# A change to a kernel

A Trainium2 kernel in raw Bass for eight cores. Each change is traced through the code before it is run; then its result is given, and at the end why.

## The inputs

From the reference program:

~~~python
D_MODEL = 1024
BATCH = 4
SEQ = 4096
DEPTH = 1
GRID_W = 64
HEAD_DIM = 64
D_ATTN = D_MODEL // 2
N_Q_HEADS = D_ATTN // HEAD_DIM
N_KV_HEADS = 2
Q_PER_KV = N_Q_HEADS // N_KV_HEADS
D_KV = N_KV_HEADS * HEAD_DIM
Q_BLOCK = 128
ROPE_THETA = 10000.0
AXIS_DIM = HEAD_DIM // 2
N_FREQ = AXIS_DIM // 2
D_LRU = D_MODEL // 2
LRU_BLOCKS = 8
LRU_BLOCK_W = D_LRU // LRU_BLOCKS
LRU_C = 8.0
CONV_W = 4
CONV_PAD = (2, 1)
N_DIR = 2
D_MIX = D_ATTN + D_LRU
D_IN = D_ATTN + 2 * D_KV + 2 * D_LRU
D_FF = 4 * D_MODEL
D_PLE = 256
NORM_EPS = 1e-6
def setup_inputs(seed: int = 0) -> dict:
    key = jax.random.key(seed)
    ks = jax.random.split(key, 24)
    f32 = jnp.float32
    nrm = lambda k, shape, s: jax.random.normal(k, shape, f32) * s
    gain = lambda k, shape: 1.0 + 0.02 * jax.random.normal(k, shape, f32)
    u = jax.random.uniform(ks[12], (DEPTH, N_DIR, D_LRU), f32, 0.9, 0.999)
    a0 = u ** (1.0 / LRU_C)
    lam = jnp.log(a0) - jnp.log1p(-a0)
    return {
        "x": nrm(ks[0], (BATCH, SEQ, D_MODEL), 1.0),
        "p": nrm(ks[1], (DEPTH, BATCH, SEQ, D_PLE), 1.0),
        "mix_norm": gain(ks[2], (DEPTH, D_MODEL)),
        "w_in": nrm(ks[3], (DEPTH, D_MODEL, D_IN), D_MODEL ** -0.5),
        "q_norm": gain(ks[4], (DEPTH, HEAD_DIM)),
        "k_norm": gain(ks[5], (DEPTH, HEAD_DIM)),
        "conv_w": nrm(ks[6], (DEPTH, CONV_W, D_LRU), CONV_W ** -0.5),
        "conv_b": nrm(ks[7], (DEPTH, D_LRU), 0.01),
        "lru_wa": nrm(ks[8], (DEPTH, N_DIR, LRU_BLOCKS, LRU_BLOCK_W, LRU_BLOCK_W), LRU_BLOCK_W ** -0.5),
        "lru_ba": nrm(ks[9], (DEPTH, N_DIR, D_LRU), 0.01),
        "lru_wx": nrm(ks[10], (DEPTH, N_DIR, LRU_BLOCKS, LRU_BLOCK_W, LRU_BLOCK_W), LRU_BLOCK_W ** -0.5),
        "lru_bx": nrm(ks[11], (DEPTH, N_DIR, D_LRU), 0.01),
        "lru_lambda": lam,
        "attn_out_norm": gain(ks[13], (DEPTH, D_ATTN)),
        "lru_out_norm": gain(ks[14], (DEPTH, D_LRU)),
        "w_out": nrm(ks[15], (DEPTH, D_MIX, D_MODEL), D_MIX ** -0.5),
        "mlp_norm": gain(ks[16], (DEPTH, D_MODEL)),
        "w_up": nrm(ks[17], (DEPTH, D_MODEL, D_FF), D_MODEL ** -0.5),
        "w_down": nrm(ks[18], (DEPTH, D_FF, D_MODEL), D_FF ** -0.5),
        "ple_norm": gain(ks[19], (DEPTH, D_MODEL)),
        "w_ple_gate": nrm(ks[20], (DEPTH, D_MODEL, D_MODEL), D_MODEL ** -0.5),
        "w_ple_proj": nrm(ks[21], (DEPTH, D_PLE, D_MODEL), D_PLE ** -0.5),
        "final_norm": gain(ks[22], (D_MODEL,)),
    }
~~~

## The kernel

This version passes the check below. Parts that the changes do not touch are left out, as marked.

~~~python
import numpy as np
import concourse.bass as bass
import concourse.mybir as mybir
from concourse.bass_utils import run_bass_kernel_spmd
F32 = mybir.dt.float32
BF16 = mybir.dt.bfloat16
ALU = mybir.AluOpType
AF = mybir.ActivationFunctionType
AX = mybir.AxisListType
D = 1024
S_FULL = 4096
TOK = 2048
D_IN = 1792
D_FF = 4096
EPS = 1e-6
# ... lines 16 to 18 left out
P_MIX, P_MLP, P_PLE, P_CONV, P_CONVB, P_LBA, P_LBX, P_LAM, P_AG, P_LG, P_FG = 0, 8, 16, 24, 44, 48, 56, 64, 72, 76, 80
M_NB, M_TMP, M_THI, M_TLO, M_HBA, M_HBX, M_HCL = 16, 17, 24, 44, 64, 72, 80
# ... lines 21 to 25 left out
    def v(self, off, dims, p0=0, np_=128):
        return bass.AP(self.ap.tensor, self.ap.offset + p0 * self.pstep + off,
                       [[self.pstep, np_]] + [list(d) for d in dims])
    def c(self, lo, hi, p0=0, np_=128):
        return self.v(lo, [[1, hi - lo]], p0, np_)
    def full(self):
        return self.c(0, self.ncols)
    def rev(self, off, n):
        return self.v(off + n - 1, [[-1, n]])
class Place:
    def __init__(self, nc, at, end):
        self.nc, self.at, self.end = nc, at, end
    def take(self, name, ncols, dt):
        t = T(self.nc, name, ncols, dt, self.at)
        self.at += (ncols * (4 if dt == F32 else 2) + 63) // 64 * 64
        assert self.at <= self.end, (name, self.at, self.end)
        return t
class Count:
    def __init__(self, sem):
        self.sem, self.n = sem, 0
    def on(self, inst):
        inst.then_inc(self.sem, 1)
        self.n += 1
        return self.n
# ... lines 50 to 63 left out
def tail_units(tb):
# ... lines 65 to 72 left out
    us += [("proj", tb, 7), ("gap", 2.5), ("hssq", tb, 2)]
    return us
COST = {"lssq": 2.0, "assq": 0.86, "out": 1.72, "hssq": 1.72, "up": 1.72, "down": 1.72, "pgate": 1.72, "proj": 0.43}
def added(tb, k):
# ... lines 77 to 83 stand in the diff
WINDOWS = [([("lssq", tb_) for tb_ in range(4)], 20, 52), (tail_units(0), 67, 131), (tail_units(1), 131, 195), (THIRD[:CUT], 195, 256)]
SLOTS = [[] for _ in range(PAIRS)]
for us_, lo_, hi_ in WINDOWS:
    costs_ = [u_[1] if u_[0] == "gap" else 0.22 if u_[0] == "hssq" and added(*u_[1:]) else COST[u_[0]] for u_ in us_]
    tot_, sum_ = sum(costs_), 0.0
    for u_, c_ in zip(us_, costs_):
# ... lines 90 to 95 stand in the diff
LAST = (REST[:4] + FOURTH[:1] + REST[4:N_DOWN] + FOURTH[1:5] + REST[N_DOWN:-1] + FOURTH[5:9] + REST[-1:] + FOURTH[9:])
BESIDE = {u_ for s_ in SLOTS for u_ in s_}
UNITS = [u_ for s_ in SLOTS for u_ in s_] + LAST
# ... lines 99 to 106 stand in the diff
        EMPTIED.append((e_, 1 + sum(1 for x_, _ in EMPTIED if x_ == e_)))
        if i_ < len(UNITS) - len(LAST):
            BANK.append(6 + k_ % 2)
        else:
            BANK.append((6, 7, 0, 1, 2, 3)[k_ % 6])
        USE_BEFORE.append(max([j_ for j_ in range(k_) if BANK[j_] == BANK[k_]] + [-1]))
# ... lines 113 to 120 left out
for u_ in UNITS:
    if piece_of(u_) is not None:
        if piece_of(u_) not in PIECES:
# ... lines 124 to 127 left out
def build_program():
    nc = bass.Bass("TRN2", target_bir_lowering=False)
    def din(name, shape):
        return nc.dram_tensor(name, list(shape), F32, kind="ExternalInput").ap()
# ... lines 132 to 134 left out
    ropeC = din("ropeC", [S_FULL, 64])
    ropeS = din("ropeS", [S_FULL, 64])
    gqk = din("gqk", [1, 256])
    prm_d = din("prm", [128, 96])
    wbd_d = din("wbd", [16 * 128, 128])
# ... lines 140 to 145 stand in the diff
    out_v = out_d.rearrange("(c p) n -> p c n", p=128)
    END = 229344
    K = Place(nc, 16512, END)
    identf = K.take("identf", 128, F32)
    identb = K.take("identb", 128, BF16)
    ones = K.take("ones", 128, BF16)
    onef = K.take("onef", 16, F32)
    prm = K.take("prm", 96, F32)
# ... lines 154 to 159 stand in the diff
    WP = K.take("WP", 2048, BF16)
    g0 = K.at
    GX = [K.take(f"GX{i}", TOK, BF16) for i in range(4)]
    pt_at = K.at
# ... lines 164 to 171 left out
    A = Place(nc, r0, END)
    XR = [A.take(f"XR{i}", 4100, BF16) for i in range(4)]
    c0 = A.at
    xT = [None, None, A.take("xT2", 8 * 512, BF16)]
    A.at += 6144
    sqx = A.take("sqx", 8 * 512, BF16)
    xT[0] = A.take("xT0", 8 * 512, BF16)
    xT[1] = A.take("xT1", 8 * 512, BF16)
    winq = A.take("winq", 8 * 768, BF16)
# ... lines 181 to 189 left out
    sstb = [A.take(f"sst{k}", 32, F32) for k in range(2)]
    colS = [A.take(f"colS{k}", 4, F32) for k in range(2)]
    colE = [A.take(f"colE{k}", 4, F32) for k in range(2)]
# ... lines 193 to 202 left out
    C = Place(nc, c0, END)
# ... lines 204 to 208 left out
    for i in range(N_SET):
        at_ = B if i < 2 else C
        if i == 2:
            set_at = C.at
# ... lines 213 to 216 left out
    HF = [C.take(f"HF{i}", 1024, F32) for i in range(2)]
    HB = C.take("HB", 2048, F32)
# ... lines 219 to 224 stand in the diff
    ring = [G.take(f"ring{i}", 4096, BF16) for i in range(N_RING)]
    H = [G.take(f"H{i}", 8 * 512, F32) for i in range(2)]
# ... lines 227 to 242 left out
    def PS(bank, off, dims, p0=0, np_=128):
        st = psf.ap[0][0]
        return bass.AP(psf.tensor, psf.offset + p0 * st + bank * 512 + off, [[st, np_]] + [list(d) for d in dims])
    def PSB(bank, off, dims, p0=0, np_=128):
        st = psb.ap[0][0]
        return bass.AP(psb.tensor, psb.offset + p0 * st + bank * 1024 + off, [[st, np_]] + [list(d) for d in dims])
    def PB(s):
        return PS(PAIR_OF[STEP[s]], 0, [[1, 1024]])
    def FB(u):
        return PS(BANK[USE[u]], 0, [[1, 512]])
    def sem(name):
        return nc.alloc_semaphore(name)
# ... lines 255 to 257 left out
    d_x0, d_xT, d_tab = [sem(f"d_x0{i}") for i in range(2)], [sem(f"d_xT{i}") for i in range(3)], [sem(f"d_tab{i}") for i in range(2)]
    s_const, s_pads, s_lam, s_msc, s_winq, s_winf, s_wing = (sem("s_const"), sem("s_pads"), sem("s_lam"), sem("s_msc"),
                                                             sem("s_winq"), sem("s_winf"), sem("s_wing"))
    q_act, q_dve, q_pool = sem("q_act"), sem("q_dve"), sem("q_pool")
    s_sqx, s_sqp, s_ssq, s_l, s_s, s_cpe, s_col = sem("s_sqx"), sem("s_sqp"), sem("s_ssq"), sem("s_l"), sem("s_s"), sem("s_cpe"), sem("s_col")
    s_tab, s_qkv, s_sq, s_vx, s_ss, s_srt, s_qn, s_qr = (sem("s_tab"), sem("s_qkv"), sem("s_sq"), sem("s_vx"),
                                                         sem("s_ss"), sem("s_srt"), sem("s_qn"), sem("s_qr"))
    s_cp, s_qt, s_qke, s_fm, s_fme = sem("s_cp"), sem("s_qt"), sem("s_qke"), sem("s_fm"), sem("s_fme")
    s_qk, s_exp, s_pv, s_ud, s_ua, s_y0, s_ysq = (sem("s_qk"), sem("s_exp"), sem("s_pv"), sem("s_ud"), sem("s_ua"),
                                                  sem("s_y0"), sem("s_ysq"))
    s_fp, s_fa, s_fd = sem("s_fp"), sem("s_fa"), sem("s_fd")
    s_dg, s_gelu, s_xcb, s_aa, s_mul, s_sqt, s_scan, s_yl, s_ylq, s_rl, s_yln = (
# ... lines 270 to 275 stand in the diff
    s_r, s_yan, s_hb, s_at, s_h2, s_gz, s_h3, s_o = (sem("s_r"), sem("s_yan"), sem("s_hb"), sem("s_at"), sem("s_h2"),
                                                    sem("s_gz"), sem("s_h3"), sem("s_o"))
# ... lines 278 to 283 stand in the diff
        @block.sync
        def _(e):
            def tabs(blk):
                sl, gl = blk % 2, blk * 512
                if blk >= 2:
                    e.wait_ge(s_tab, blk - 1)
                e.dma_start(out=tabC[sl].v(0, [[64, 4], [1, 64]]),
                            in_=ropeC[gl:gl + 512, :].rearrange("(t p) f -> p t f", p=128)).then_inc(d_tab[sl], 16)
                e.dma_start(out=tabS[sl].v(0, [[64, 4], [1, 64]]),
                            in_=ropeS[gl:gl + 512, :].rearrange("(t p) f -> p t f", p=128)).then_inc(d_tab[sl], 16)
            e.dma_start(out=prm.full(), in_=prm_d[:, :]).then_inc(d_prm, 16)
            e.dma_start(out=gq.full(), in_=gqk.partition_broadcast(128)).then_inc(d_prm, 16)
# ... lines 296 to 302 left out
            for c in range(8):
# ... lines 304 to 309 stand in the diff
                e.dma_start(out=H[tb % 2].v(0, [[512, 8], [1, 512]]),
                            in_=xT_v[:, :, tb * 512:(tb + 1) * 512]).then_inc(d_hx[tb % 2], 16)
            def stores(tb):
# ... lines 313 to 322 stand in the diff
                    e.wait_ge(d_cv[i], 16)
                if n >= N_RING:
                    e.wait_ge(s_fp, LAST_USE[PIECES[n - N_RING]] + 1)
# ... lines 326 to 331 stand in the diff
                e.wait_ge(s_o, 24 + k + 1)
# ... lines 333 to 337 left out
        def _(e):
            q = Count(q_pool)
            def x_load(blk):
                e.dma_start(out=xT[blk % 3].v(0, [[512, 8], [1, 512]]),
                            in_=xT_v[:, :, blk * 512:(blk + 1) * 512]).then_inc(d_xT[blk % 3], 16)
            def square(out, in_):
                return e.tensor_tensor(out=out, in0=in_, in1=in_, op=ALU.mult)
# ... lines 345 to 360 left out
            def squares(blk):
                e.wait_ge(d_xT[blk % 3], 16 * ((blk - 1) // 3 + 1))
                e.wait_ge(s_ssq, blk)
                for c in range(4, 8):
                    i_ = square(sqx.c(c * 512, (c + 1) * 512), xT[blk % 3].c(c * 512, (c + 1) * 512))
# ... lines 366 to 372 stand in the diff
                if t >= 2:
                    e.wait_ge(s_qr, t - 1)
# ... lines 375 to 383 left out
                e.wait_ge(q.sem, q.n)
                if o:
                    e.tensor_tensor(out=qr.v(0, [[32, 2], [64, 8], [1, 32]]), in0=sq_.v(0, [[256, 2], [32, 8], [1, 32]]),
                                    in1=t2.v(0, [[256, 2], [32, 8], [1, 32]]), op=ALU.add)
                e.tensor_tensor(out=qr.v(512, [[32, 2], [64, 2], [1, 32]]), in0=sq_.v(512, [[64, 2], [32, 2], [1, 32]]),
                                in1=t2.v(512, [[64, 2], [32, 2], [1, 32]]), op=ALU.add).then_inc(s_qr, 1)
            for t in range(32):
# ... lines 391 to 397 stand in the diff
                if t == 3:
# ... lines 399 to 402 left out
                        e.memset(XR[j].c(4098, 4100), 0.0).then_inc(s_pads, 1)
# ... lines 404 to 409 stand in the diff
                    e.wait_ge(s_qkv, 24)
# ... lines 411 to 422 left out
            def lssq(tb):
                if tb == 0:
                    e.wait_ge(s_yg, 8)
                if tb >= 2:
                    e.wait_ge(s_fp, USE["lssq", tb - 2] + 1)
# ... lines 428 to 433 stand in the diff
                e.wait_ge(s_y0, u + 1)
                square(ysq[u % 4].full(), y0[u % 4].full()).then_inc(s_ysq, 1)
            def h_sq(tb, d, k):
                if added(tb, k):
# ... lines 438 to 442 left out
                    e.wait_ge(q.sem, q.n)
# ... lines 444 to 457 left out
            def up(tb, j):
# ... lines 459 to 463 left out
            def down(tb, d, part):
# ... lines 465 to 469 left out
            def proj(tb, d):
                if d == 0:
                    e.wait_ge(s_fp, USE["hssq", tb, 1] + 1)
                e.wait_ge(s_h3, 8 * tb + d + 1)
                h_sq(tb, d, 2)
            def hssq(tb, k):
                if tb == 3 and k == 2:
                    e.wait_ge(s_r, ROOT["hssq", tb, 2])
# ... lines 478 to 484 stand in the diff
                for u in SLOTS[m] if m < PAIRS else []:
                    if u[0] in todo:
                        todo[u[0]](*u[1:])
# ... lines 488 to 491 left out
        def _(e):
            def mm(out, lhsT, rhs, start, stop):
                return e.matmul(out, lhsT=lhsT, rhs=rhs, start=start, stop=stop)
# ... lines 495 to 503 left out
            def cols(blk):
                e.wait_ge(s_l, blk + 1)
                for i in range(4):
                    i_ = mm(PS(6, i, [[1, 1]]), lb[blk % 2].c(i * 128, (i + 1) * 128, np_=1), onef.c(0, 1, np_=1), True, True)
                i_.then_inc(s_cpe, 1)
            def qk_transpose(t):
                e.wait_ge(s_qr, t + 1)
# ... lines 511 to 517 stand in the diff
            def fm_group(blk, j, n):
                if n == 0:
# ... lines 520 to 528 left out
            def qkv(t):
                blk, i = t // 4, t % 4
                x_, b0 = xT[blk % 3], (t % 2) * 2
# ... lines 532 to 534 left out
                elif i == 0:
                    e.wait_ge(d_xT[blk % 3], 16 * ((blk - 1) // 3 + 1))
                if t >= 2:
                    e.wait_ge(s_vx, t - 1)
                    e.wait_ge(s_qn, t - 1)
# ... lines 540 to 549 stand in the diff
            ssq(0)
            qkv(0)
# ... lines 552 to 578 left out
            qk_transpose(30)
            def qk(n):
# ... lines 581 to 586 stand in the diff
                            QT[qb].c(g * 512, (g + 1) * 512, p0=64 * h2, np_=64), True, True)
                i_.then_inc(s_qk, 1)
# ... lines 589 to 605 left out
            def mu(u, w, lo, rhs, start, stop):
                if u not in BESIDE:
                    return mm(FB(u), w.c(lo, lo + 128), rhs, start, stop)
                for h in range(4):
                    i_ = mm(PS(BANK[USE[u]], 0, [[1, 512]], p0=32 * h, np_=32), w.c(lo + 32 * h, lo + 32 * h + 32), rhs, start, stop)
                return i_
            def bank_free(k):
# ... lines 613 to 618 stand in the diff
                e.wait_ge(s_ylq, tb + 1)
                for cc in range(4):
                    i_ = mu(u, ones, 0, ylq[tb % 2].c(cc * 512, (cc + 1) * 512), cc == 0, cc == 3)
                i_.then_inc(s_fp, 1)
            def assq(tb):
# ... lines 624 to 646 left out
            def hssq(tb, k):
# ... lines 648 to 657 left out
            def up(tb, j):
# ... lines 659 to 667 left out
            def down(tb, d, part):
# ... lines 669 to 680 left out
            def pgate(tb, d):
# ... lines 682 to 689 left out
                i_.then_inc(s_fp, 1)
            def proj(tb, d):
# ... lines 692 to 695 left out
                    e.wait_ge(d_wp, 16)
                for c in range(2):
# ... lines 698 to 704 stand in the diff
                e.wait_ge(s_dgl, cc + 1)
                for half in range(2):
# ... lines 707 to 711 left out
            def gate(g, ty):
# ... lines 713 to 715 left out
                for half in range(2):
                    i_ = mm(PS(PAIR_OF[STEP["gate", g, ty]] + half, 0, [[1, 512]]), wbd.c(k, k + 128),
                            xcb[CONV_OF[g] % 4].c(half * 512, half * 512 + 512), True, True)
                i_.then_inc(s_rp, 1)
            for k, s in enumerate(STEPS):
# ... lines 721 to 726 stand in the diff
                elif k == 2:
                    qk_transpose(31)
# ... lines 729 to 731 left out
                elif k == 3:
                    e.wait_ge(s_qke, 32)
                    e.wait_ge(s_col, 8)
# ... lines 735 to 763 left out
        def _(e):
            q = Count(q_act)
            def act(out, in_, func, **kw):
                return e.activation(out=out, in_=in_, func=func, **kw)
            loaded = []
            def table(*names):
                if not loaded or loaded[-1] not in names:
                    e.preload_act_table_set(TABLES[names[0]])
                    loaded.append(names[0])
# ... lines 773 to 788 left out
            def logs(blk):
# ... lines 790 to 793 left out
                act(lb[blk % 2].full(), PS(6, 0, [[1, 512]]), AF.Ln, scale=1.0 / D, bias=EPS).then_inc(s_l, 1)
                e.wait_ge(s_l, blk + 1)
                act(sb[blk % 2].full(), lb[blk % 2].full(), AF.Exp, scale=-0.5).then_inc(s_s, 1)
# ... lines 797 to 806 stand in the diff
                e.wait_ge(s_qkv, t + 1)
                if t >= 2:
                    e.wait_ge(s_qr, t - 1)
                act(sqb[k].c(so, 640), PS(b0, 0, [[1, 640 - so]]), AF.Square).then_inc(s_sq, 1)
# ... lines 811 to 814 left out
                e.wait_ge(s_col, blk + 1)
# ... lines 816 to 828 stand in the diff
                e.wait_ge(s_fme, fm_before(4))
                table("gelu")
# ... lines 831 to 834 left out
            for c in range(8):
                e.wait_ge(d_wsq[c], 16)
                act(winq.c(c * 768, (c + 1) * 768), wsq[c].full(), AF.Copy, scale=prm.c(P_MIX + c, P_MIX + c + 1)).then_inc(s_winq, 1)
# ... lines 838 to 848 left out
            for t in range(32):
# ... lines 850 to 853 left out
                if t == 1:
                    for c in range(8):
                        e.wait_ge(d_wsg[c], 16)
                        act(winf.c(c * 1024 + 512, c * 1024 + 1024), wsg[c].full(), AF.Copy,
                            scale=prm.c(P_MIX + c, P_MIX + c + 1)).then_inc(s_wing, 1)
# ... lines 859 to 869 left out
            def gate(g, ty):
# ... lines 871 to 876 left out
                act((LA, LI)[ty][k].full(), PB(("gate", g, ty)), AF.Tanh, scale=0.5,
                    bias=misc.c((M_HBA, M_HBX)[ty] + col, (M_HBA, M_HBX)[ty] + col + 1)).then_inc(s_ra, 1)
            def decay(g):
# ... lines 880 to 883 left out
                act(LA[k].full(), LA[k].full(), AF.Exp, scale=misc.c(M_HCL + col, M_HCL + col + 1),
                    bias=misc.c(M_HCL + col, M_HCL + col + 1)).then_inc(s_aa, 1)
            def square(g):
                e.wait_ge(s_aa, g + 1)
                if g >= 3:
                    e.wait_ge(s_mul, g - 2)
                q.on(act(LR[g % 3].full(), LA[g % N_SET].full(), AF.Square))
                return q.n
# ... lines 892 to 911 left out
            def exp(n):
# ... lines 913 to 918 left out
                act(PT[n % 4].full(), PS(2 * (n % 2), 0, [[1, 1024]]), AF.Exp, scale=SCALE,
                    bias=misc.c(M_NB, M_NB + 1)).then_inc(s_exp, 1)
            def sums_out(u):
# ... lines 922 to 924 left out
                act(y0[u % 4].full(), PS(4, 0, [[1, 512]]), AF.Copy).then_inc(s_ua, 1)
            def lssq(tb):
                u = ("lssq", tb)
                table("ln")
                e.wait_ge(s_fp, USE[u] + 1)
                if tb >= 2:
                    e.wait_ge(s_yln, 4 * (tb - 1))
# ... lines 932 to 937 stand in the diff
                e.wait_ge(s_fa, EMPTIED[USE[u]][1])
                act(rr[ri % 2].full(), rr[ri % 2].full(), AF.Exp, scale=power).then_inc(s_r, 1)
            def assq(tb):
# ... lines 941 to 943 left out
                else:
                    e.wait_ge(s_fd, EMPTIED[USE["pgate", min(tb - 1, 1), 7]][1])
                root(("assq", tb), 0, 1.0 / 512, -0.5)
            def hssq(tb, k):
# ... lines 948 to 957 left out
            def up(tb, j):
# ... lines 959 to 963 left out
            def h_bf(tb, gcol, d):
                act(HB_[tb].c(d * 512, (d + 1) * 512), H[tb % 2].c(d * 512, (d + 1) * 512), AF.Copy,
                    scale=prm.c(gcol + d, gcol + d + 1)).then_inc(s_hb, 1)
# ... lines 967 to 975 left out
            def pgate_after(tb, d):
                e.wait_ge(s_fd, EMPTIED[USE["pgate", tb, d]][1])
                table("tanh")
                act(gz[d % 2].full(), gz[d % 2].full(), AF.Tanh, scale=0.5).then_inc(s_gz, 1)
            def proj_after(tb, d):
# ... lines 981 to 987 stand in the diff
                if m < PAIRS:
# ... lines 989 to 1000 left out
        def _(e):
            q = Count(q_dve)
            def tt(out, in0, in1, op):
                return e.tensor_tensor(out=out, in0=in0, in1=in1, op=op)
# ... lines 1005 to 1022 left out
            ts(misc.c(M_NB, M_NB + 1), misc.c(M_NB, M_NB + 1), -8.0, ALU.mult).then_inc(s_msc, 1)
            def tabs(blk):
                sl = blk % 2
                e.wait_ge(d_tab[sl], 32 * (blk // 2 + 1))
# ... lines 1027 to 1039 stand in the diff
                    e.tensor_reduce(out=sst.c(0, 8), in_=sq_.v(0, [[32, 8], [256, 2], [1, 32]]), axis=AX.XY, op=ALU.add)
                e.tensor_reduce(out=sst.c(8, 10), in_=sq_.v(512, [[32, 2], [64, 2], [1, 32]]), axis=AX.XY,
# ... lines 1042 to 1048 stand in the diff
                e.wait_ge(s_srt, t + 1)
                if o:
                    tt(qn.v(0, [[256, 2], [32, 8], [1, 32]]), PS(b0, 0, [[256, 2], [32, 8], [1, 32]]),
                       sst.v(20, [[0, 2], [1, 8], [0, 32]]), ALU.mult)
                tt(qn.v(512, [[64, 2], [32, 2], [1, 32]]), PS(b0, ko, [[64, 2], [32, 2], [1, 32]]),
                   sst.v(28, [[0, 2], [1, 2], [0, 32]]), ALU.mult).then_inc(s_qn, 1)
# ... lines 1055 to 1059 left out
                i_ = tt(sq_.v(512, [[64, 2], [32, 2], [1, 32]]), qn.v(512, [[64, 2], [32, 2], [1, 32]]),
                        GCk[sl].v(i * 64, [[32, 2], [0, 2], [1, 32]]), ALU.mult)
                if o:
# ... lines 1063 to 1069 stand in the diff
                e.wait_ge(q.sem, n_)
                tt(qr.v(512, [[32, 2], [64, 2], [1, 32]]), sq_.v(512, [[64, 2], [32, 2], [1, 32]]),
                   t2.v(512, [[64, 2], [32, 2], [1, 32]]), ALU.add).then_inc(s_qr, 1)
# ... lines 1073 to 1140 left out
            def scan(g):
# ... lines 1142 to 1149 left out
                if d == 0:
                    init = HF[0].c(1023, 1024) if p else 0.0
                    o_, a_, u_ = hf.full(), la.full(), li.full()
                else:
                    init = 0.0 if p == 3 else HB.c(1024, 1025) if p == 0 else HF[(j - 1) % 2].c(0, 1)
                    o_ = hf.rev(0, 1024) if p >= 2 else HB.rev(p * 1024, 1024)
                    a_, u_ = la.rev(0, 1024), li.rev(0, 1024)
                e.tensor_tensor_scan(out=o_, data0=a_, data1=u_, initial=init, op0=ALU.mult,
                                     op1=ALU.add).then_inc(s_scan, 1)
                if d == 0:
                    if p == 0:
                        e.wait_ge(s_rp, STEP["conv", cc * 4 + 3] + 1)
                    lo, hi = p * 1024, p * 1024 + 1024
# ... lines 1163 to 1181 left out
            for p in range(2):
                for cc in range(4):
                    lo, hi = p * 1024, p * 1024 + 1024
                    tt(YLF[cc].c(lo, hi), YLF[cc].c(lo, hi), GX[cc].c(lo, hi), ALU.mult).then_inc(s_yg, 1)
            def sums_out(u):
# ... lines 1187 to 1189 left out
                tt(dn[u % 2].c(0, 512, np_=64), PS(5, 0, [[1, 512]], np_=64), dn[u % 2].c(0, 512, p0=64, np_=64), ALU.add).then_inc(s_ud, 1)
            def recip(u, k):
# ... lines 1192 to 1196 left out
                if k == 3:
                    e.wait_ge(q.sem, q.n)
                    for i in range(4):
# ... lines 1200 to 1205 stand in the diff
                for cc in range(4):
                    stt(GX[cc].c(tb * 512, (tb + 1) * 512), YLF[cc].c(tb * 512, (tb + 1) * 512),
                        prm.c(P_LG + cc, P_LG + cc + 1), rlt[tb % 2].full(), ALU.mult, ALU.mult).then_inc(s_yln, 1)
            def assq(tb):
                if tb == 0:
                    e.wait_ge(s_yln, 16)
                e.wait_ge(s_r, ROOT["assq", tb])
                for g in range(4):
                    stt(yan[g].full(), y0[g].full(), prm.c(P_AG + g, P_AG + g + 1), rr[0].full(), ALU.mult,
                        ALU.mult).then_inc(s_yan, 1)
# ... lines 1216 to 1225 left out
            def down(tb, d, part):
# ... lines 1227 to 1238 left out
            def pgate(tb, d):
# ... lines 1240 to 1247 left out
            def proj(tb, d):
# ... lines 1249 to 1254 left out
            def hssq(tb, k):
                if k == 2:
                    e.wait_ge(s_r, ROOT["hssq", tb, 2])
                    e.wait_ge(s_h3, 8 * tb + 8)
                    if tb == 3:
                        e.wait_ge(s_fg, 8)
                        for d in range(0, 8, 2):
                            tt(fgh[d].full(), fgh[d].full(), rr[1].full(), ALU.mult).then_inc(s_o, 1)
                        return
# ... lines 1264 to 1270 stand in the diff
                if m and m % 16 == 0:
                    sums_out(m // 16 - 1)
                for u in SLOTS[m] if m < PAIRS else []:
# ... lines 1274 to 1288 left out
def _rope_tables_local(t):
# ... lines 1290 to 1298 left out
    C = np.concatenate([cs.reshape(S_FULL, 32), cs.reshape(S_FULL, 32)], axis=1)
# ... lines 1300 to 1418 left out
~~~

## The check

Each version is built for the chip and then run in the instruction-level simulator with its race detector on. The run must end, and the outputs must be finite and agree with the reference within bounds. A version can fail by a data race, a semaphore race, a deadlock, NaN or inf, wrong values, a read of memory that it has not written, or a refusal by the build. The simulator fills memory that was never written with NaN and refuses most reads of bytes that still belong to an earlier tile.

## Change 1, to the kernel above

~~~diff
--- before.py
+++ after.py
@@ -77,7 +77,7 @@
     return tb < 2 or (tb == 2 and k == 0)
 def squares_until(tb, k):
     return sum(1 if added(t_, k) else 8 for t_ in range(tb + 1))
-EMPTIES = {"lssq": "a", "assq": "a", "out": "d", "hssq": "a", "up": "a", "down": "d", "pgate": "d", "proj": "d"}
+EMPTIES = {"lssq": "a", "assq": "a", "out": "d", "hssq": "a", "up": "a", "down": "d", "pgate": "d", "proj": "d", "qp": "d", "qt": "d"}
 PAIRS = NIT // 2
 THIRD = tail_units(2)
 CUT = THIRD.index(("down", 2, 6, 0))
@@ -90,6 +90,10 @@
         if u_[0] != "gap":
             SLOTS[min(hi_ - 1, lo_ + int((hi_ - lo_) * sum_ / tot_))].append(u_)
         sum_ += c_
+for t_ in range(4, 16):
+    p_ = 9 + round(3.6 * (t_ - 4))
+    for u_, o_ in ((("qp", t_, 0), 0), (("qp", t_, 1), 1), (("qs", t_), 2), (("qn", t_), 4), (("qt", t_), 7)):
+        SLOTS[p_ + o_].append(u_)
 REST = [u_ for u_ in THIRD[CUT:] if u_[0] != "gap"]
 FOURTH = [u_ for u_ in tail_units(3) if u_[0] != "gap"]
 N_DOWN = sum(1 for u_ in REST if u_[0] == "down")
@@ -99,8 +103,8 @@
 USE, EMPTIED, BANK, USE_BEFORE = {}, [], [], []
 for i_, u_ in enumerate(UNITS):
     if u_[0] in EMPTIES:
-        if u_[0] == "down" and u_[3]:
-            USE[u_] = USE[u_[:3] + (0,)]
+        if u_[0] in ("down", "qp") and u_[-1]:
+            USE[u_] = USE[u_[:-1] + (0,)]
             continue
         USE[u_] = k_ = len(EMPTIED)
         e_ = EMPTIES[u_[0]]
@@ -140,6 +144,8 @@
     wst_d = din("wst", [20 * 128, 4096])
     w_proj = din("w_proj", [128, 2048])
     out_d = nc.dram_tensor("out", [D, TOK], F32, kind="ExternalOutput").ap()
+    wqb_d = nc.dram_tensor("wqb", [128, 4096], BF16).ap()
+    xb_d = nc.dram_tensor("xb", [3 * 128, 4096], BF16).ap()
     wbf_d = nc.dram_tensor("wbf", [20 * 128, 4096], BF16).ap()
     w_in_v = w_in.rearrange("(c p) n -> p c n", p=128)
     xT_v = xT_d.rearrange("(c p) n -> p c n", p=128)
@@ -154,6 +160,7 @@
     gq = K.take("gq", 256, F32)
     misc = K.take("misc", 96, F32)
     thb = K.take("thb", 20, BF16)
+    colQ = K.take("colQ", 16, F32)
     KT = [K.take(f"KT{i}", 512, BF16) for i in range(8)]
     VX = [K.take(f"VX{i}", 4 * 192, BF16) for i in range(8)]
     QT = [K.take(f"QT{i}", 4 * 512, BF16) for i in range(4)]
@@ -219,6 +226,17 @@
     YLF = [T(nc, f"YLF{i}", TOK, F32, r0 + i * 8256) for i in range(4)]
     ylq = [T(nc, f"ylq{i}", 4 * 512, BF16, set_at + i * 4096) for i in range(2)]
     rlt = [T(nc, f"rlt{i}", 512, F32, set_at + 8192 + i * 2048) for i in range(2)]
+    Q = Place(nc, set_at + 12288, END)
+    wq = Q.take("wq", 8 * 512, BF16)
+    xq = [Q.take(f"xq{i}", 8 * 512, BF16) for i in range(3)]
+    tqC = [Q.take(f"tqC{i}", 256, F32) for i in range(3)]
+    tqS = [Q.take(f"tqS{i}", 256, F32) for i in range(3)]
+    qf = [Q.take(f"qf{i}", 512, F32) for i in range(2)]
+    sqf = [Q.take(f"sqf{i}", 512, F32) for i in range(2)]
+    qnf = [Q.take(f"qnf{i}", 512, F32) for i in range(2)]
+    t2f = [Q.take(f"t2f{i}", 512, F32) for i in range(2)]
+    qrf = [Q.take(f"qrf{i}", 512, BF16) for i in range(3)]
+    ssf = [Q.take(f"ssf{i}", 32, F32) for i in range(2)]
     AT = T(nc, "AT", 32 * 512, BF16, r0)
     fgh = [T(nc, f"fgh{d}", 512, F32, r0 + d * 2048) for d in range(8)]
     G = Place(nc, c0, END)
@@ -270,6 +288,9 @@
         sem("s_dg"), sem("s_gelu"), sem("s_xcb"), sem("s_aa"), sem("s_mul"), sem("s_sqt"), sem("s_scan"), sem("s_yl"),
         sem("s_ylq"), sem("s_rl"), sem("s_yln"))
     s_dgl = sem("s_dgl")
+    d_wqs, d_xs, d_wq, d_xq, d_tq = sem("d_wqs"), sem("d_xs"), sem("d_wq"), [sem(f"d_xq{i}") for i in range(3)], sem("d_tq")
+    s_tq, s_sqq, s_ssf, s_srq, s_qnq, s_cpq, s_qrq = (sem("s_tq"), sem("s_sqq"), sem("s_ssf"), sem("s_srq"), sem("s_qnq"),
+                                                      sem("s_cpq"), sem("s_qrq"))
     s_rp, s_ra, s_rd, s_yg = sem("s_rp"), sem("s_ra"), sem("s_rd"), sem("s_yg")
     d_cv = [sem(f"d_cv{i}") for i in range(20)]
     d_ring, d_hx, d_pb, d_out = [sem(f"d_ring{i}") for i in range(N_RING)], [sem(f"d_hx{i}") for i in range(2)], sem("d_pb"), sem("d_out")
@@ -278,6 +299,10 @@
     s_hs, s_fg, s_op = [sem(f"s_hs{k}") for k in range(3)], sem("s_fg"), sem("s_op")
     def own(blk):
         return blk < 4
+    def with_q(blk):
+        return blk == 0
+    def col_e(blk, i):
+        return colQ.c(4 * blk + i, 4 * blk + i + 1) if own(blk) else colE[blk % 2].c(i, i + 1)
     def fm_before(blk):
         return 8 * blk if blk <= 4 else 32 + 4 * (blk - 4)
     with nc.Block() as block:
@@ -304,6 +329,13 @@
                 e.dma_start(out=wsg[c].full(), in_=w_in_v[:, c, 1280:D_IN]).then_inc(d_wsg[c], 16)
             for blk in range(1, 8):
                 tabs(blk)
+                if blk == 1:
+                    e.wait_ge(s_winq, 8)
+                    e.dma_start(out=wqb_d[:, :].rearrange("p (c n) -> p c n", c=8),
+                                in_=winq.v(0, [[768, 8], [1, 512]])).then_inc(d_wqs, 16)
+                if blk < 4:
+                    e.wait_ge(d_xT[blk % 3], 16)
+                    e.dma_start(out=xb_d[(blk - 1) * 128:blk * 128, :], in_=xT[blk % 3].full()).then_inc(d_xs, 16)
             def x_load(tb):
                 if tb >= 2:
                     e.wait_ge(d_out, 8 * 16 * (tb - 1))
@@ -313,10 +345,21 @@
                 for d in range(8):
                     e.wait_ge(s_o, 8 * tb + d + 1)
                     e.dma_start(out=out_v[:, d, tb * 512:(tb + 1) * 512], in_=H[tb % 2].c(d * 512, (d + 1) * 512)).then_inc(d_out, 16)
+            e.wait_ge(s_scan, 24)
+            e.wait_ge(s_yl, 8)
+            e.wait_ge(d_wqs, 16)
+            e.wait_ge(d_xs, 48)
+            e.dma_start(out=wq.full(), in_=wqb_d[:, :]).then_inc(d_wq, 16)
+            for b in range(3):
+                lo = (b + 1) * 512
+                e.dma_start(out=xq[b].full(), in_=xb_d[b * 128:(b + 1) * 128, :]).then_inc(d_xq[b], 16)
+                e.dma_start(out=tqC[b].v(0, [[64, 4], [1, 64]]),
+                            in_=ropeC[lo:lo + 512, :].rearrange("(t p) f -> p t f", p=128)).then_inc(d_tq, 16)
+                e.dma_start(out=tqS[b].v(0, [[64, 4], [1, 64]]),
+                            in_=ropeS[lo:lo + 512, :].rearrange("(t p) f -> p t f", p=128)).then_inc(d_tq, 16)
             e.wait_ge(s_yln, 16)
-            e.wait_ge(s_scan, 24)
+            e.wait_ge(s_fp, USE["qt", 15] + 1)
             x_load(0)
-            x_load(1)
             for n, w in enumerate(PIECES):
                 tb, i = divmod(w, 20)
                 if tb == 0:
@@ -326,6 +369,8 @@
                 e.dma_start(out=ring[n % N_RING].full(), in_=wbf_d[i * 128:(i + 1) * 128, :]).then_inc(d_ring[n % N_RING], 16)
                 if i == 4 and tb:
                     stores(tb - 1)
+                if i == 4 and tb == 0:
+                    x_load(1)
                 if i == 11 and 1 <= tb < 3:
                     x_load(tb + 1)
             for k in range(4):
@@ -366,7 +411,7 @@
                 i_.then_inc(s_sqp, 1)
             def rotate(t):
                 blk, i, k = t // 4, t % 4, t % 2
-                o, sl = own(blk), blk % 2
+                o, sl = with_q(blk), blk % 2
                 sq_, qn, t2, qr = sqb[k], qnb[k], t2b[k], qrb[t % 3]
                 if i == 0:
                     e.wait_ge(s_tab, blk + 1)
@@ -391,7 +436,7 @@
                 blk, i = t // 4, t % 4
                 if 4 <= blk < 7 and i == 1:
                     squares(blk + 1)
-                if own(blk):
+                if with_q(blk):
                     rotate(t)
                 if t == 1:
                     x_load(2)
@@ -404,6 +449,8 @@
                 if i == 0 and 1 <= blk < 6:
                     e.wait_ge(s_fm, fm_before(blk))
                     e.wait_ge(s_qkv, 4 * blk)
+                    if 2 <= blk < 5:
+                        e.wait_ge(d_xs, 16 * (blk - 1))
                     x_load(blk + 2)
                 if t == 24:
                     e.wait_ge(s_fm, fm_before(6))
@@ -428,6 +475,22 @@
                 for cc in range(4):
                     i_ = square(ylq[tb % 2].c(cc * 512, (cc + 1) * 512), YLF[cc].c(tb * 512, (tb + 1) * 512))
                 i_.then_inc(s_ylq, 1)
+            def qp(t, part):
+                if part:
+                    e.wait_ge(s_fd, EMPTIED[USE["qp", t, 0]][1])
+                    square(sqf[t % 2].full(), qf[t % 2].full()).then_inc(s_sqq, 1)
+            def qn(t):
+                blk, i, k = t // 4, t % 4, t % 2
+                e.wait_ge(s_tq, blk)
+                e.wait_ge(s_qnq, t - 3)
+                q.on(e.tensor_tensor(out=t2f[k].v(0, [[256, 2], [32, 8], [1, 32]]), in0=qnf[k].v(256, [[-256, 2], [32, 8], [1, 32]]),
+                                     in1=tqS[blk - 1].v(i * 64, [[32, 2], [0, 8], [1, 32]]), op=ALU.mult))
+                if t >= 7:
+                    e.wait_ge(s_fp, USE["qt", t - 3] + 1)
+                e.wait_ge(s_cpq, t - 3)
+                e.wait_ge(q.sem, q.n)
+                e.tensor_tensor(out=qrf[t % 3].v(0, [[32, 2], [64, 8], [1, 32]]), in0=sqf[k].v(0, [[256, 2], [32, 8], [1, 32]]),
+                                in1=t2f[k].v(0, [[256, 2], [32, 8], [1, 32]]), op=ALU.add).then_inc(s_qrq, 1)
             def y_sq(u):
                 if u >= 4:
                     e.wait_ge(s_fp, USE["assq", u // 4 - 1] + 1)
@@ -478,7 +541,7 @@
                     e.wait_ge(s_fg, 8)
                     for d in range(1, 8, 2):
                         e.tensor_tensor(out=fgh[d].full(), in0=fgh[d].full(), in1=rr[1].full(), op=ALU.mult).then_inc(s_op, 1)
-            todo = {"lssq": lssq, "out": out, "up": up, "down": down, "proj": proj, "hssq": hssq}
+            todo = {"lssq": lssq, "out": out, "up": up, "down": down, "proj": proj, "hssq": hssq, "qp": qp, "qn": qn}
             for m in range(PAIRS + 3):
                 if m >= 18 and (m - 18) % 16 == 0:
                     y_sq((m - 18) // 16)
@@ -511,7 +574,7 @@
                 if t >= 1:
                     e.wait_ge(s_qke, t)
                 qr = qrb[t % 3]
-                if own(t // 4):
+                if with_q(t // 4):
                     for g in range(4):
                         e.transpose(out=PSB(7, g * 128, [[1, 128]]), in_=qr.c(g * 128, (g + 1) * 128), identity=identb.full())
                 e.transpose(out=PSB(7, 512, [[1, 128]]), in_=qr.c(512, 640), identity=identb.full()).then_inc(s_qt, 1)
@@ -540,10 +603,10 @@
                 for c in range(8):
                     if t == 0:
                         e.wait_ge(s_winq, c + 1)
-                    if own(blk):
+                    if with_q(blk):
                         mm(PS(b0, 0, [[1, 512]]), x_.c(c * 512 + i * 128, c * 512 + (i + 1) * 128),
                            winq.c(c * 768, c * 768 + 512), c == 0, c == 7)
-                    i_ = mm(PS(b0 + own(blk), 0, [[1, 256]]), x_.c(c * 512 + i * 128, c * 512 + (i + 1) * 128),
+                    i_ = mm(PS(b0 + with_q(blk), 0, [[1, 256]]), x_.c(c * 512 + i * 128, c * 512 + (i + 1) * 128),
                             winq.c(c * 768 + 512, c * 768 + 768), c == 0, c == 7)
                 i_.then_inc(s_qkv, 1)
             e.wait_ge(s_const, 1)
@@ -581,6 +644,8 @@
                 qb, g, kt = n // 128, (n // 32) % 4, n % 32
                 if n >= 2:
                     e.wait_ge(s_exp, n - 1)
+                if n == 128:
+                    e.wait_ge(s_fd, EMPTIED[USE["qt", 15]][1])
                 for h2 in range(2):
                     i_ = mm(PS(2 * (n % 2) + h2, 0, [[1, 512]]),
                             KT[kt // 4].c((kt % 4) * 128, (kt % 4 + 1) * 128, p0=64 * h2, np_=64),
@@ -613,6 +678,24 @@
                 if USE_BEFORE[k] >= 0:
                     by, n = EMPTIED[USE_BEFORE[k]]
                     e.wait_ge(s_fa if by == "a" else s_fd, n)
+            def qp(t, part):
+                u, blk, i = ("qp", t, part), t // 4, t % 4
+                if part == 0:
+                    bank_free(USE[u])
+                    e.wait_ge(d_wq, 16)
+                    e.wait_ge(d_xq[blk - 1], 16)
+                for c in range(4 * part, 4 * part + 4):
+                    i_ = mu(u, xq[blk - 1], c * 512 + i * 128, wq.c(c * 512, (c + 1) * 512), c == 0, c == 7)
+                if part:
+                    i_.then_inc(s_fp, 1)
+            def qt(t):
+                u = ("qt", t)
+                bank_free(USE[u])
+                e.wait_ge(s_qrq, t - 3)
+                for g in range(4):
+                    i_ = e.transpose(out=PSB(BANK[USE[u]], g * 128, [[1, 128]]), in_=qrf[t % 3].c(g * 128, (g + 1) * 128),
+                                     identity=identb.full())
+                i_.then_inc(s_fp, 1)
             def lssq(tb):
                 u = ("lssq", tb)
                 bank_free(USE[u])
@@ -698,7 +781,7 @@
                     i_ = mu(u, WP, d * 256 + c * 128, pb.c(c * 512, (c + 1) * 512), c == 0, c == 1)
                 i_.then_inc(s_fp, 1)
             todo = {"lssq": lssq, "assq": assq, "out": out, "hssq": hssq, "up": up,
-                    "down": down, "pgate": pgate, "proj": proj}
+                    "down": down, "pgate": pgate, "proj": proj, "qp": qp, "qt": qt}
             def conv(n):
                 cc, p = n // 4, 3 - n % 4
                 e.wait_ge(s_dg, cc + 1)
@@ -721,6 +804,7 @@
                 if k == 0:
                     e.wait_ge(s_fme, 48)
                     e.wait_ge(s_pads, 4)
+                    e.wait_ge(d_wqs, 16)
                 elif k == 1:
                     e.wait_ge(s_vx, 31)
                     e.wait_ge(s_qn, 31)
@@ -797,10 +881,11 @@
             def columns(blk):
                 e.wait_ge(s_cpe, blk + 1)
                 act(colS[blk % 2].full(), PS(6, 0, [[1, 4]]), AF.Exp, scale=-0.5)
-                act(colE[blk % 2].full(), PS(6, 0, [[1, 4]]), AF.Exp, bias=float(np.log(EPS))).then_inc(s_col, 1)
+                act(colQ.c(4 * blk, 4 * blk + 4) if own(blk) else colE[blk % 2].full(), PS(6, 0, [[1, 4]]), AF.Exp,
+                    bias=float(np.log(EPS))).then_inc(s_col, 1)
             def part1(t):
                 blk, i, k = t // 4, t % 4, t % 2
-                o = own(blk)
+                o = with_q(blk)
                 b0 = (t % 2) * 2
                 so, lo = (0, 0) if o else (512, 8)
                 vo = 640 if o else 128
@@ -816,13 +901,13 @@
                 act(VX[blk].v(i * 192, [[128, 2], [1, 64]]), PS(b0, vo, [[64, 2], [1, 64]]), AF.Copy,
                     scale=colS[blk % 2].c(i, i + 1)).then_inc(s_vx, 1)
                 e.wait_ge(s_ss, t + 1)
-                q.on(act(sstb[k].c(10 + lo, 20), sstb[k].c(lo, 10), AF.Ln, scale=1.0 / 64, bias=colE[blk % 2].c(i, i + 1)))
+                q.on(act(sstb[k].c(10 + lo, 20), sstb[k].c(lo, 10), AF.Ln, scale=1.0 / 64, bias=col_e(blk, i)))
                 e.wait_ge(q.sem, q.n)
                 act(sstb[k].c(20 + lo, 30), sstb[k].c(10 + lo, 20), AF.Exp, scale=-0.5).then_inc(s_srt, 1)
             def part2(t):
                 blk, i = t // 4, t % 4
                 e.wait_ge(s_qt, t + 1)
-                if own(blk):
+                if with_q(blk):
                     act(QT[blk].v(i * 128, [[512, 4], [1, 128]]), PSB(7, 0, [[128, 4], [1, 128]]), AF.Copy)
                 act(KT[blk].c(i * 128, (i + 1) * 128), PSB(7, 512, [[1, 128]]), AF.Copy).then_inc(s_qke, 1)
             def gelu():
@@ -932,6 +1017,15 @@
                 act(rlt[tb % 2].full(), FB(u), AF.Ln, scale=1.0 / 512, bias=EPS).then_inc(s_fa, 1)
                 e.wait_ge(s_fa, EMPTIED[USE[u]][1])
                 act(rlt[tb % 2].full(), rlt[tb % 2].full(), AF.Exp, scale=-0.5).then_inc(s_rl, 1)
+            def qs(t):
+                k = t % 2
+                table("ln")
+                e.wait_ge(s_ssf, t - 3)
+                if t >= 6:
+                    e.wait_ge(s_qnq, t - 5)
+                q.on(act(ssf[k].c(8, 16), ssf[k].c(0, 8), AF.Ln, scale=1.0 / 64, bias=colQ.c(t, t + 1)))
+                e.wait_ge(q.sem, q.n)
+                act(ssf[k].c(16, 24), ssf[k].c(8, 16), AF.Exp, scale=-0.5).then_inc(s_srq, 1)
             def root(u, ri, scale, power):
                 e.wait_ge(s_fp, USE[u] + 1)
                 act(rr[ri % 2].full(), FB(u), AF.Ln, scale=scale, bias=EPS).then_inc(s_fa, 1)
@@ -981,7 +1075,7 @@
                 if tb == 3:
                     e.wait_ge(s_h3, 8 * tb + d + 1)
                     act(fgh[d].full(), H[1].c(d * 512, (d + 1) * 512), AF.Copy, scale=prm.c(P_FG + d, P_FG + d + 1)).then_inc(s_fg, 1)
-            todo = {"lssq": lssq, "assq": assq, "hssq": hssq, "up": up}
+            todo = {"lssq": lssq, "assq": assq, "hssq": hssq, "up": up, "qs": qs}
             after = {"out": out_after, "down": down_after, "pgate": pgate_after, "proj": proj_after}
             before = None
             for m in range(PAIRS + 1):
@@ -1027,13 +1121,13 @@
                 if blk >= 2:
                     e.wait_ge(s_qr, 4 * (blk - 1))
                 tC, tS = tabC[sl].v(0, [[64, 4], [1, 64]]), tabS[sl].v(0, [[64, 4], [1, 64]])
-                if own(blk):
+                if with_q(blk):
                     tt(GCq[sl].v(0, [[64, 4], [1, 64]]), tC, gq.v(0, [[0, 4], [1, 64]]), ALU.mult)
                     tt(GSq[sl].v(0, [[64, 4], [1, 64]]), tS, gq.v(64, [[0, 4], [1, 64]]), ALU.mult)
                 tt(GCk[sl].v(0, [[64, 4], [1, 64]]), tC, gq.v(128, [[0, 4], [1, 64]]), ALU.mult)
                 tt(GSk[sl].v(0, [[64, 4], [1, 64]]), tS, gq.v(192, [[0, 4], [1, 64]]), ALU.mult).then_inc(s_tab, 1)
             def part1(t):
-                o, k = own(t // 4), t % 2
+                o, k = with_q(t // 4), t % 2
                 sq_, sst = sqb[k], sstb[k]
                 e.wait_ge(s_sq, t + 1)
                 if o:
@@ -1042,7 +1136,7 @@
                                 op=ALU.add).then_inc(s_ss, 1)
             def part2(t):
                 blk, i, k = t // 4, t % 4, t % 2
-                o, sl = own(blk), blk % 2
+                o, sl = with_q(blk), blk % 2
                 b0 = (t % 2) * 2
                 ko = 512 if o else 0
                 sq_, qn, sst = sqb[k], qnb[k], sstb[k]
@@ -1063,7 +1157,7 @@
                     i_.then_inc(s_cp, 1)
                     return
                 t2, qr = t2b[k], qrb[t % 3]
-                e.wait_ge(s_qr, max(t - 1, 16))
+                e.wait_ge(s_qr, max(t - 1, 4))
                 n_ = q.on(tt(t2.v(512, [[64, 2], [32, 2], [1, 32]]), qn.v(576, [[-64, 2], [32, 2], [1, 32]]),
                              GSk[sl].v(i * 64, [[32, 2], [0, 2], [1, 32]]), ALU.mult))
                 e.wait_ge(s_qt, t - 2)
@@ -1200,6 +1294,41 @@
                         y_ = y0[u % 4].c(0, 512, p0=32 * i, np_=32)
                         i_ = tt(y_, y_, d_.c(0, 512, p0=32 * (i // 2), np_=32), ALU.mult)
                     i_.then_inc(s_y0, 1)
+            def qp(t, part):
+                if part:
+                    if t >= 6:
+                        e.wait_ge(s_sqq, t - 5)
+                    e.wait_ge(s_fp, USE["qp", t, 0] + 1)
+                    e.tensor_copy(out=qf[t % 2].full(), in_=FB(("qp", t, 0))).then_inc(s_fd, 1)
+            def qs(t):
+                k = t % 2
+                if t % 4 == 0:
+                    b = t // 4 - 1
+                    e.wait_ge(d_tq, 32 * (b + 1))
+                    for t_, o in ((tqC[b], 0), (tqS[b], 64)):
+                        i_ = tt(t_.v(0, [[64, 4], [1, 64]]), t_.v(0, [[64, 4], [1, 64]]), gq.v(o, [[0, 4], [1, 64]]), ALU.mult)
+                    i_.then_inc(s_tq, 1)
+                if t >= 6:
+                    e.wait_ge(s_srq, t - 5)
+                e.wait_ge(s_sqq, t - 3)
+                e.tensor_reduce(out=ssf[k].c(0, 8), in_=sqf[k].v(0, [[32, 8], [256, 2], [1, 32]]), axis=AX.XY,
+                                op=ALU.add).then_inc(s_ssf, 1)
+            def qn(t):
+                blk, i, k = t // 4, t % 4, t % 2
+                e.wait_ge(s_tq, blk)
+                e.wait_ge(s_srq, t - 3)
+                if t >= 6:
+                    e.wait_ge(s_qrq, t - 5)
+                tt(qnf[k].v(0, [[256, 2], [32, 8], [1, 32]]), qf[k].v(0, [[256, 2], [32, 8], [1, 32]]),
+                   ssf[k].v(16, [[0, 2], [1, 8], [0, 32]]), ALU.mult).then_inc(s_qnq, 1)
+                e.wait_ge(s_qnq, t - 3)
+                tt(sqf[k].v(0, [[256, 2], [32, 8], [1, 32]]), qnf[k].v(0, [[256, 2], [32, 8], [1, 32]]),
+                   tqC[blk - 1].v(i * 64, [[32, 2], [0, 8], [1, 32]]), ALU.mult).then_inc(s_cpq, 1)
+            def qt(t):
+                u, blk, i = ("qt", t), t // 4, t % 4
+                e.wait_ge(s_fp, USE[u] + 1)
+                e.tensor_copy(out=QT[blk].v(i * 128, [[512, 4], [1, 128]]),
+                              in_=PSB(BANK[USE[u]], 0, [[128, 4], [1, 128]])).then_inc(s_fd, 1)
             def lssq(tb):
                 e.wait_ge(s_rl, tb + 1)
                 e.wait_ge(s_yg, 8)
@@ -1264,7 +1393,7 @@
                     for d in range(8):
                         stt(h(tb, d), h(tb, d), prm.c(P_FG + d, P_FG + d + 1), rr[1].full(), ALU.mult, ALU.mult).then_inc(s_o, 1)
             todo = {"lssq": lssq, "assq": assq, "out": out,
-                    "down": down, "pgate": pgate, "proj": proj, "hssq": hssq}
+                    "down": down, "pgate": pgate, "proj": proj, "hssq": hssq, "qp": qp, "qs": qs, "qn": qn, "qt": qt}
             after = {"up": up_after}
             before = None
             for m in range(PAIRS + 2):
~~~

### Trace

1. The hunks, in the diff's order.
 - `EMPTIES` gains "qp" and "qt", both emptied by "d".
 - `SLOTS` gains qp/qs/qn/qt for t = 4..15, and the `USE` alias generalises to `u_[:-1] + (0,)`.
 - New DRAM `wqb_d` and `xb_d`; new `colQ` (64 bytes); new tiles wq, xq, tqC, tqS, qf, sqf, qnf, t2f, qrf, ssf at `set_at + 12288`.
 - New semaphores d_wqs, d_xs, d_wq, d_xq[3], d_tq, s_tq and others; new helpers `with_q` and `col_e`.
 - Sync: saves of winq and of xT blocks 1..3, reloads after the scans, a move of `x_load(1)`, and a wait on "qt",15 before `x_load(0)`.
 - Pool: `own` becomes `with_q`, a d_xs wait before `x_load(blk + 2)`, new qp and qn.
 - PE: qp, qt, a wait at n == 128, a d_wqs wait at k == 0. ACT: colQ, qs. DVE: qp, qs, qn, qt, and `max(t - 1, 4)`.

2. Slots. `p_ = 9 + round(3.6*(t_-4))` gives 9, 13, 16, 20, 23, 27, 31, 34, 38, 41, 45, 49. The second halves of qp fall at 10, 14, 17, 21, 24, 28, 32, 35, 39, 42, 46, 50. The qt units fall at 16, 20, 23, 27, 30, 34, 38, 41, 45, 48, 52, 56. lssq costs 2.0 of 8.0 over 32 slots, so it stands at 20, 28, 36, 44.

3. Does any banked unit come between the halves of one qp? No qt slot equals a second-half slot. At 28, lssq(1) was appended first, so it stands between ("qp",9,0) in 27 and ("qp",9,1) in 28. With qp(9) at index k, lssq(1) is k+1 and takes the other of banks 6 and 7, so PE does not wait for qp(9) to be emptied.

4. That order also skews `s_fp`: lssq(1) raises it to k+1 and the second half of qp to k+2. DVE's qp(9,1) waits only for k+1, so could it copy a half-finished sum? In slot order DVE first runs lssq(1), which waits `s_rl` 2. ACT gives that after `e.wait_ge(s_fp, USE[u] + 1)`, which is k+2, so the second half is complete. PE's qp(9,1) waits for no result of DVE's lssq, so there is no cycle. The order holds through s_rl.

5. Operands. mu writes 32-column tiles in one bank over 512 fp32. qt transposes bf16 `qrf` to a bf16 view of 512 of 1024 elements, and DVE reads it. Pool's qn and square touch SBUF only, which the Trainium skill's PSUM page requires of GpSimd. These close.

6. Blocks 1..3 now take the key-only path. K lands in bank `b0 + with_q(blk)` = b0, with `vo` = 128 and `so` = 512. s_cp now rises only for t = 0..3. DVE at t = 4 waits s_qr 4, which is Pool's last increment, so the two incrementers are ordered. `colQ.c(t, t + 1)` equals 4*blk + i, written by ACT before `s_col`. This closes.

7. Chain of one t. DVE copies qf and raises s_fd; Pool squares and raises s_sqq; DVE reduces, s_ssf; ACT takes logarithm and exponential, s_srq; DVE multiplies, s_qnq and s_cpq; Pool adds, s_qrq; PE transposes, DVE fills QT. At t = 4 every count is 1 and at t = 15 every count is 12. Reuse of index t % 2 is guarded: s_sqq t-5 for qf, s_srq t-5 for ssf, s_qrq t-5 for qnf. At n = 128 PE waits for qt(15), issued in slot 56. No cycle shows.

8. Space. Q takes 8192 + 24576 + 6144 + 16384 + 3072 + 256 = 58624 bytes beyond rlt's end at `set_at + 12288`. The takes that fix the value of set_at, and y0 and dn, are in lines left out, so the total and overlaps cannot be formed. The ring and H loads follow the wait on "qt",15, which covers their overlap.

9. The xT saves. Sync runs `e.wait_ge(d_xT[blk % 3], 16)` and then a DMA with `.then_inc(d_xs, 16)` for blk 1, 2, 3. For blk 3 this is xT[0], whose d_xT count is indeed 16 by the formula in `squares`. Between save 1 and save 2, sync waits `s_tab` 1 and `d_xT[2]` 16, never d_xs.

10. Who reads d_xs? Pool at blk = 2 waits `16 * (blk - 1)` = 16, then `x_load(4)` overwrites xT[1], the source of save 1. At that point save 2 may have been issued, its data having come from the x_load at t == 1. Does 16 mean save 1? The Trainium skill's DMA page says that completion is not FIFO per issuing engine, and that two DMAs in flight on one semaphore let the later one's increments fill the count. So 16 can be save 2's sixteen, or a mixture. At blk = 3 the wait for 32 can likewise be met with save 3's help. The final wait of 48 on sync is a full count and is sound.

11. Does something else prove save 1 done? Pool's other waits there are s_fm and s_qkv, both PE progress. Neither follows from the save's DMA. The wait stands open.

12. The same for d_tq. Sync issues six table DMAs with `.then_inc(d_tq, 16)` and no wait among them. DVE's `e.wait_ge(d_tq, 32 * (b + 1))` waits 32 for b = 0 and 64 for b = 1 while up to 96 can arrive in any order. Then `tt(t_...)` reads tqC[0] and tqS[0]. Here all six are in flight together, so the partial counts do not identify block 0. The neighbouring d_xq has one semaphore per block, as d_tab, d_xT, d_ring and d_cv have in the passing code; d_tq and d_xs do not.

13. Other shared DMA counts: d_wqs and d_wq each have a single DMA; d_out is waited for at 128 with eight stores issued, a full count. These close.

14. Weighing. The compute chain, banks and key-only path hold on the printed lines; the unseen placement cannot be judged. Two waits on partial counts of a semaphore shared by unordered DMAs stay open, d_xs first in time and d_tq certain to have several in flight. A checker of semaphores should object to waits that different increments can meet; the overwrite of xT[1] and the table read would be the resulting data hazards. The forecast is a semaphore race.

Verdict before the run: it fails with a semaphore race (chance of passing: 17 in 100).

### Result

The version failed with a semaphore race.

~~~text
SemaphoreRace: Pool (I-643) waits for semaphore $187 d_xs >= 16, which can be met by SP (I-285) (incremented it to 16) and also by SP (I-295) (incremented it to 48): on hardware the wait may pass after either.
~~~

## Trying a fix

Step 10 found it: Pool (I-643) is the block-2 wait on $187 `d_xs` >= 16, SP (I-285) save 1, and SP (I-295), reaching 48, save 3. Each save needs its own semaphore. Step 12's `d_tq` is the same slip; its tables can count on `d_xq[b]`.

~~~diff
--- before.py
+++ after.py
@@ -289,5 +289,6 @@
         sem("s_ylq"), sem("s_rl"), sem("s_yln"))
     s_dgl = sem("s_dgl")
-    d_wqs, d_xs, d_wq, d_xq, d_tq = sem("d_wqs"), sem("d_xs"), sem("d_wq"), [sem(f"d_xq{i}") for i in range(3)], sem("d_tq")
+    d_wqs, d_wq = sem("d_wqs"), sem("d_wq")
+    d_xs, d_xq = [sem(f"d_xs{i}") for i in range(3)], [sem(f"d_xq{i}") for i in range(3)]
     s_tq, s_sqq, s_ssf, s_srq, s_qnq, s_cpq, s_qrq = (sem("s_tq"), sem("s_sqq"), sem("s_ssf"), sem("s_srq"), sem("s_qnq"),
                                                       sem("s_cpq"), sem("s_qrq"))
@@ -336,5 +337,5 @@
                 if blk < 4:
                     e.wait_ge(d_xT[blk % 3], 16)
-                    e.dma_start(out=xb_d[(blk - 1) * 128:blk * 128, :], in_=xT[blk % 3].full()).then_inc(d_xs, 16)
+                    e.dma_start(out=xb_d[(blk - 1) * 128:blk * 128, :], in_=xT[blk % 3].full()).then_inc(d_xs[blk - 1], 16)
             def x_load(tb):
                 if tb >= 2:
@@ -349,5 +350,6 @@
             e.wait_ge(s_yl, 8)
             e.wait_ge(d_wqs, 16)
-            e.wait_ge(d_xs, 48)
+            for b in range(3):
+                e.wait_ge(d_xs[b], 16)
             e.dma_start(out=wq.full(), in_=wqb_d[:, :]).then_inc(d_wq, 16)
             for b in range(3):
@@ -355,7 +357,7 @@
                 e.dma_start(out=xq[b].full(), in_=xb_d[b * 128:(b + 1) * 128, :]).then_inc(d_xq[b], 16)
                 e.dma_start(out=tqC[b].v(0, [[64, 4], [1, 64]]),
-                            in_=ropeC[lo:lo + 512, :].rearrange("(t p) f -> p t f", p=128)).then_inc(d_tq, 16)
+                            in_=ropeC[lo:lo + 512, :].rearrange("(t p) f -> p t f", p=128)).then_inc(d_xq[b], 16)
                 e.dma_start(out=tqS[b].v(0, [[64, 4], [1, 64]]),
-                            in_=ropeS[lo:lo + 512, :].rearrange("(t p) f -> p t f", p=128)).then_inc(d_tq, 16)
+                            in_=ropeS[lo:lo + 512, :].rearrange("(t p) f -> p t f", p=128)).then_inc(d_xq[b], 16)
             e.wait_ge(s_yln, 16)
             e.wait_ge(s_fp, USE["qt", 15] + 1)
@@ -451,5 +453,5 @@
                     e.wait_ge(s_qkv, 4 * blk)
                     if 2 <= blk < 5:
-                        e.wait_ge(d_xs, 16 * (blk - 1))
+                        e.wait_ge(d_xs[blk - 2], 16)
                     x_load(blk + 2)
                 if t == 24:
@@ -684,5 +686,5 @@
                     bank_free(USE[u])
                     e.wait_ge(d_wq, 16)
-                    e.wait_ge(d_xq[blk - 1], 16)
+                    e.wait_ge(d_xq[blk - 1], 48)
                 for c in range(4 * part, 4 * part + 4):
                     i_ = mu(u, xq[blk - 1], c * 512 + i * 128, wq.c(c * 512, (c + 1) * 512), c == 0, c == 7)
@@ -1305,5 +1307,5 @@
                 if t % 4 == 0:
                     b = t // 4 - 1
-                    e.wait_ge(d_tq, 32 * (b + 1))
+                    e.wait_ge(d_xq[b], 48)
                     for t_, o in ((tqC[b], 0), (tqS[b], 64)):
                         i_ = tt(t_.v(0, [[64, 4], [1, 64]]), t_.v(0, [[64, 4], [1, 64]]), gq.v(o, [[0, 4], [1, 64]]), ALU.mult)
~~~

Pool at blocks 2, 3 and 4 waits for the full 16 of save 1, 2 or 3, whose buffer it overwrites. Each `d_xq[b]` gains 48 from one input and two table loads, and PE and DVE wait for all 48, so no partial count remains. Two semaphores more for `d_xs` and one fewer for `d_tq` make a net one. The wait graph gains no cycle. The unseen placement over `y0`, `dn` and the older tiles may still hide a data race. Chance of passing: 70 in 100.

The patched version passed the check.

The run confirms that semaphores of their own for the three saves, with the tables counted on `d_xq[b]`, clear the check; the patched version was not run on a chip. The patch cures the fault and keeps the whole change. It adds one wait that the data does not call for: PE's first `qp` of a block now also waits for that block's two table loads. The words "Each save needs its own semaphore" are too strict: a wait by sync for the full count of the earlier saves before it issues the next one would order the increments as well; that form was not run. No run tested the table hunks alone, so their need is not proven.

## Why change 1 failed

The rule is that of the Trainium skill's DMA page: when unordered DMAs are in flight on one semaphore, a count below their total does not show which have landed. Before the change `xT` had no save to read it, so the waits on `s_fm` and `s_qkv` before `x_load(blk + 2)` sufficed. On a chip (not run) the load could replace `xT[1]` while save 1 still reads it, so `xb_d` could hold block 4's values in block 1's rows.

The trace in hindsight. The forecast was right. Step 10 decided it: 16 on `d_xs` need not mean save 1. It offered save 2 as the rival; the message names save 3, by the same mechanism.

Step 7 is false in "at t = 15 every count is 12". Its chain includes `s_fd`, which the qt units raise too: when qp 15 is emptied, 12 qp and 10 qt (t = 4 to 13) give 22. The code waits by `EMPTIED`, so nothing breaks.

Step 12's second fault, the shared `d_tq`, was reported by no run; the patched version drops that semaphore and counts the tables on `d_xq[b]`. The step is inexact in giving `d_tab`, `d_xT` and `d_ring` one semaphore per block: they have one per buffer (two, three and `N_RING`), used again for later blocks or pieces. Step 8 rested on left-out lines; step 4 partly on loop bodies left out. The patched version's pass supports the closures of steps 3 to 6, and the rest of step 7, in the simulator.

To carry over. When a change makes several DMAs raise one semaphore without a wait between them, check every wait for less than the total that may have been issued by then: such a count does not say which DMA landed, and the buffer then overwritten or read is unprotected unless something else orders it after its DMA.
